# A change to a kernel

A Trainium2 kernel in Tile. Each change is traced through the code before it is run; then its result is given, and at the end why.

## The inputs

From the reference program:

~~~python
D_MODEL = 1024
BATCH = 1
SEQ = 512
DEPTH = 2
GRID_W = 64
CTX_LEN = 256
N_EVEN = (DEPTH + 1) // 2
N_ODD = DEPTH // 2
N_MOD = 6
ATT_WIDTH = D_MODEL // 2
HY_WIDTH = D_MODEL - ATT_WIDTH
ATT_V_DIM = 128
ATT_HEADS = ATT_WIDTH // ATT_V_DIM
ATT_QK_DIM = ATT_V_DIM // 2
Q_COLS = ATT_HEADS * 2 * ATT_QK_DIM
K_COLS = ATT_HEADS * 2 * ATT_QK_DIM
V_COLS = ATT_HEADS * ATT_V_DIM
KV_START = Q_COLS
HY_START = Q_COLS + K_COLS + V_COLS
HY_COLS = 3 * HY_WIDTH
IN_COLS = HY_START + HY_COLS
Q_BLOCK = 128
ROPE_BASE = 10000.0
HY_POS_EMB = 33
HY_FILTER_HIDDEN = 64
HY_SHORT_CONV = 3
HY_DECAY_TARGET = 1e-2
HY_FAST_DECAY_PCT = 0.3
HY_SLOW_DECAY_PCT = 1.5
HY_FILTER_STD = 0.005
POOL_WINDOWS = (2, 4, 8, 16)
POOL_GROUPS = len(POOL_WINDOWS)
POOL_GROUP_DIM = D_MODEL // POOL_GROUPS
D_FF = 4 * D_MODEL
NORM_EPS = 1e-6
SUBLN_EPS = 1e-5
LRU_WIDTH = D_MODEL
LRU_BLOCKS = 8
LRU_BLOCK_W = LRU_WIDTH // LRU_BLOCKS
CONV_W = 4
LRU_C = 8.0
MLA_HEADS = 8
QK_NOPE = 128
QK_ROPE = 64
def setup_inputs(seed=0):
    out = dict(first_inputs(seed))
    for name, value in second_inputs(seed + 1).items():
        if name != "x":
            out[name + "_2"] = value
    return out
def setup_inputs(seed=0):
    import zlib
    import numpy as np
    out = dict(_drawn_inputs(seed))
    spreads = {}
    factors = {'norm1_g': 3.292,
     'mix_b_out': 6.543,
     'lam_q1': 7.462,
     'lam_k1': 3.005,
     'lam_q2': 8.0,
     'lam_k2': 6.724,
     'subln_g': 5.003,
     'hy_conv_b': 8.0,
     'hy_pos_b1': 8.0,
     'hy_freq1': 8.0,
     'hy_pos_b2': 7.807,
     'hy_freq2': 8.0,
     'pool_scale': 4.847,
     'conv_b_2': 4.994,
     'lru_ba_2': 47.095,
     'lru_bx_2': 21.934,
     'q_norm_g_2': 8.0,
     'kv_norm_g_2': 8.0,
     'final_norm_g_2': 26.456}
    for name, (base, spread) in spreads.items():
        noise = np.random.default_rng([zlib.crc32(name.encode()), seed]).standard_normal(out[name].shape)
        drawn = base * np.exp(spread * noise) if base else spread * noise
        out[name] = jnp.asarray(drawn.astype(out[name].dtype))
    for name, factor in factors.items():
        out[name] = (out[name] * factor).astype(out[name].dtype)
    return out
~~~

## The kernel

This version passes the check below. Parts that the changes do not touch are left out, as marked.

~~~python
import math
from collections import deque
from contextlib import ExitStack
import numpy as np
import concourse.bass as bass
import concourse.tile as tile
from concourse import mybir
from concourse._compat import with_exitstack
F32 = mybir.dt.float32
F32R = mybir.dt.float32r
I32 = mybir.dt.int32
AF = mybir.ActivationFunctionType
# ... lines 13 to 16 left out
TC = 256
# ... lines 18 to 42 left out
def r(t):
    return t.bitcast(F32R)
# ... lines 45 to 50 left out
class Prog:
# ... lines 52 to 55 left out
        self.V, self.S, self.G, self.PE, self.SP = nc.vector, nc.scalar, nc.gpsimd, nc.tensor, nc.sync
# ... lines 57 to 62 left out
        self.ps_s = pool("pss", 2, space=PSUM)
# ... lines 64 to 68 left out
        self.parts = []
        self.pieces = []
        self.cur_h = self.cur_l = self.cur = 0
# ... lines 72 to 75 left out
        self.l_eng = self.V
# ... lines 77 to 79 left out
    def get(self):
        self.free -= 1
        assert self.free >= 0
        self.low = min(self.low, self.free)
        t = self.slot_p.tile([128, 512], F32, tag="slot", name="slot")
        self.live.add(id(t))
        return t
    def put(self, *ts):
        for t in ts:
            if isinstance(t, (tuple, list)):
                self.put(*t)
            else:
                self.live.remove(id(t))
                self.free += 1
    def pair(self):
        return self.get(), self.get()
    def ps(self):
        return self.ps_p.tile([128, 512], F32, tag="ps", name="ps")
# ... lines 98 to 104 left out
    def wpiece(self, label, w, k0, kc, n0, nc_, by_k=False, shift=None):
        src = w[k0:k0 + kc * 128, n0:n0 + nc_].rearrange("(k p) n -> p k n", p=128)
        parts = []
# ... lines 108 to 118 left out
    def ada_pieces(self, layer, half, which=(0, 1)):
        w = self.a["ada_w"][layer] if layer < 2 else self.a["w_ada_2"][layer - 2]
        for i in which:
            src = w[i * 512:(i + 1) * 512, half * 512:(half + 1) * 512].rearrange("(k p) n -> p k n", p=128)
            self.piece(f"ada{layer}.{half}", [((4, 512), src)], [("ada", None, (layer, half, i))])
    def _dma_to(self, idx):
        while self.dma_at <= min(idx, len(self.pieces) - 1):
            p = self.pieces[self.dma_at]
            raw = self.raw_p.tile([128, 2048], F32, tag="raw", name="raw")
            (shape, src), = p["srcs"]
            n = shape[0] * shape[1]
            p["raw"] = raw[:, 0:n].rearrange("p (a b) -> p a b", b=shape[1])
            p["idx"] = self.dma_at
            self.SP.dma_start(out=p["raw"], in_=src)
            self.dma_at += 1
    def _done_part(self, p):
        p["left"] -= 1
        if p["left"] == 0:
            self._dma_to(p["idx"] + RAW_BUFS)
    def _emit_h(self):
# ... lines 139 to 149 left out
        for k in range(0, kc, step):
            kk = min(step, kc - k)
# ... lines 152 to 156 left out
    def _emit_l(self):
# ... lines 158 to 163 left out
        elif kind == "w":
            W = Weights()
# ... lines 166 to 181 left out
    def _shift_pool(self, src, half):
        sh, acc = self.modv(1, 0), self.get()
        for g in range(2):
            for c in range(2):
                i = 2 * g + c
                o, k = acc[:, g * 256:(g + 1) * 256], half * 4 + i
                if c == 0:
                    self.V.tensor_scalar(o, src[:, i, :], sh[:, k:k + 1], None, op0=ALU.mult)
                else:
                    self.V.scalar_tensor_tensor(o, src[:, i, :], sh[:, k:k + 1], o, op0=ALU.mult, op1=ALU.add)
        self.pool_acc.append(acc)
    def _shift_step(self, src, layer, which, k0):
        sh = self.modv(layer, which)
        if k0 == 0:
            self.shift_acc = self.get()
        acc = self.shift_acc
        for i in range(src.shape[1]):
            k = k0 + i
            if k == 0:
                self.V.tensor_scalar(acc[:], src[:, i, :], sh[:, k:k + 1], None, op0=ALU.mult)
            else:
                self.V.scalar_tensor_tensor(acc[:], src[:, i, :], sh[:, k:k + 1], acc[:], op0=ALU.mult, op1=ALU.add)
    def _count_w(self, lo, hi):
        return sum(1 for _, part in self.parts[lo:hi] if part[0] == "w")
    def start_stream(self):
        self._dma_to(RAW_BUFS - 1)
    def prefetch(self, n_ahead):
        n = len(self.parts)
        while self.cur_h < n and self._count_w(self.cur, self.cur_h) < n_ahead + 1:
            if self.parts[self.cur_h][1][0] == "raw":
                break
            self._catch(self.cur_h)
            self._emit_h()
        while self.cur_l < self.cur_h and (
            self._count_w(self.cur, self.cur_l) < n_ahead or self.parts[self.cur_l][1][0] == "ada"
        ):
            self._emit_l()
    def _catch(self, i):
        while self.parts[i][0]["raw"] is None:
            assert self.cur_l < self.cur_h
            self._emit_l()
    def consume_raw(self, label):
        p, part = self.parts[self.cur]
        assert part[0] == "raw" and p["label"] == label, (p["label"], label)
        self.cur += 1
        self.cur_h = self.cur_l = self.cur
        return p
    def consume(self, label):
        while self.parts[self.cur][1][0] == "ada":
            if self.cur_l <= self.cur:
                self.cur_h = max(self.cur_h, self.cur + 1)
                while self.cur_l <= self.cur:
                    self._emit_l()
            self.cur += 1
        p, part = self.parts[self.cur]
        assert p["label"] == label, (p["label"], label)
        while self.cur_h <= self.cur:
            self._catch(self.cur_h)
            self._emit_h()
        while self.cur_l <= self.cur:
            self._emit_l()
        W = p["hl"].pop(id(part))
        self.cur += 1
        self.prefetch(self.look)
        return W
    def _ada_step(self, p, layer, half, i):
        raw = p["raw"]
        s = self.s_lat if layer < 2 else self.col("c_2", 0, 8)
        if i == 0:
            acc = self.ada_acc[layer, half] = self.get()
        else:
            acc = self.ada_acc[layer, half]
        for k in range(4):
            sc = s[:, i * 4 + k:i * 4 + k + 1]
            if i == 0 and k == 0:
                self.V.tensor_scalar(acc[:], raw[:, k, :], sc, None, op0=ALU.mult)
            else:
                self.V.scalar_tensor_tensor(acc[:], raw[:, k, :], sc, acc[:], op0=ALU.mult, op1=ALU.add)
        if i == 1:
            del self.ada_acc[layer, half]
            self.ada_sums(acc, half)
            self.pending.append((layer, half))
    def ada_sums(self, acc, half):
        t = self.get()
        self.V.transpose(out=t[:], in_=acc[:])
        self.put(acc, t)
        self.V.tensor_reduce(self.ada_r[:, half * 16:(half + 1) * 16], t[:].rearrange("p (b i) -> p b i", i=32),
                             axis=AX.X, op=ALU.add)
    def flush_into(self, out, src):
        x = src.rearrange("p (c q) -> p q c", q=4)
        for q in range(4):
            self.PE.matmul(out, lhsT=self.sel[:, 96 - 32 * q:224 - 32 * q], rhs=x[:, q, :], start=(q == 0), stop=(q == 3))
    def flush(self, layer):
        todo = [h for lay, h in self.pending if lay == layer]
        self.pending = [e for e in self.pending if e[0] != layer]
        while todo:
            half, n = todo[0], 1
            while n < len(todo) and todo[n] == half + n:
# ... lines 280 to 282 left out
            ps = self.ps_s.tile([128, 512], F32, tag="pss", name="pss")
            self.flush_into(ps[:, 0:4 * n], self.ada_r[:, half * 16:(half + n) * 16])
            b = self.col("ada_b", layer * 48, 48) if layer < 2 else self.col("b_ada_2", (layer - 2) * 48, 48)
            cs = slice(half * 4, (half + n) * 4)
            self.V.tensor_tensor(self.mod[layer][:, cs], ps[:, 0:4 * n], b[:, cs], op=ALU.add)
# ... lines 288 to 292 left out
    def col(self, name, off=0, n=1):
        at = COL_AT[name] + off
        return self.cols[:, at:at + n]
    def mm3(self, out, w, x, start, stop):
        (wh, wl), (xh, xl) = w, x
        self.PE.matmul(out, lhsT=wh, rhs=xh, start=start, stop=False)
        self.PE.matmul(out, lhsT=wl, rhs=xh, start=False, stop=False)
        self.PE.matmul(out, lhsT=wh, rhs=xl, start=False, stop=stop)
    def gemm(self, label, x, n_tiles, evac, outer=0, looks=None):
# ... lines 302 to 304 left out
        if outer:
# ... lines 306 to 310 left out
            pss = [self.ps() for _ in ws]
            for k in range(kc):
                for n, (i, j) in enumerate(((0, 0), (1, 0), (0, 1))):
                    for ps, w in zip(pss, ws):
                        self.PE.matmul(ps[:], lhsT=w[k][i], rhs=xs[k][j], start=(k == 0 and n == 0),
                                       stop=(k == kc - 1 and n == 2))
            for m, (ps, w) in enumerate(zip(pss, ws)):
# ... lines 318 to 336 left out
    def steps(self, gen):
        def step():
            if next(gen, self) is not self:
# ... lines 340 to 344 left out
    def gemm1(self, label, xs):
        self.tick()
        w = self.consume(label)
        ps = self.ps()
        for k, x in enumerate(xs):
# ... lines 350 to 352 left out
    def split(self, src, dst=None, n=T, eng=None):
        h, l = dst or self.pair()
        self.S.copy(r(h)[:, 0:n], src)
        (eng or self.V).tensor_tensor(r(l)[:, 0:n], src, h[:, 0:n], op=ALU.subtract)
        return h, l
    def stat_new(self):
        return dict(acc=None, last=None)
    def stat_add(self, st, x, n=T, last=False, scale=1.0, eng=None):
# ... lines 361 to 364 left out
        elif st["acc"] is None:
            st["acc"] = sq
        else:
            (eng or self.G).tensor_tensor(st["acc"][:, 0:n], st["acc"][:, 0:n], sq[:, 0:n], op=ALU.add)
# ... lines 369 to 383 left out
    def bcast(self, y, nt, pool=None, tag="ps"):
        bc = (pool or self.ps_p).tile([128, 512], F32, tag=tag, name=tag)
        for t in range(nt):
            self.PE.transpose(bc[:, t * 128:(t + 1) * 128], y[:, t:t + 1].to_broadcast([128, 128]), self.ident[:])
        return bc
    def stat_ms(self, st, width, eps, n=T):
        nt = n // 128
        ms = None
        for s in (st["acc"], st["last"]):
            if s is None:
                continue
            ps = self.ps_s.tile([128, 512], F32, tag="pss", name="pss")
            for t in range(nt):
                self.PE.matmul(ps[:, t:t + 1], lhsT=s[:, t * 128:(t + 1) * 128], rhs=self.ones[:, 0:1],
# ... lines 398 to 412 left out
    def head_x(self, k):
        hl = self.pair()
        x, g = self.x[k], self.head_g[:, k:k + 1]
        self.S.activation(r(hl[0])[:], x[:], AF.Copy, scale=g)
        self.gx.append(hl)
        for i in range(max(k - 1, 0), k if k < 7 else 8):
            h, l = self.gx[i]
            self.V.scalar_tensor_tensor(r(l)[:], self.x[i][:], self.head_g[:, i:i + 1], h[:], op0=ALU.mult, op1=ALU.subtract)
    def head(self, chain, gs, sh, evac):
        PE, V = self.PE, self.V
        look, self.look = self.look, 0
        ws = [self.consume("head") for _ in range(4)]
        self.look = look
        pss = [self.ps() for _ in range(4)]
        def group(ks):
            for k in ks:
                w, x = ws[k // 2][k % 2], self.gx[k]
                for n, (i, j) in enumerate(((0, 0), (1, 0), (0, 1))):
                    for m, ps in enumerate(pss):
                        PE.matmul(ps[:], lhsT=w[i][:, m * 128:(m + 1) * 128], rhs=r(x[j])[:], start=(k == 0 and n == 0),
# ... lines 433 to 438 left out
        ps = self.ps_s.tile([128, 512], F32, tag="pss", name="pss")
        for m in range(4):
            PE.matmul(ps[:, m:m + 1], lhsT=self.shift_acc[:, m * 128:(m + 1) * 128], rhs=self.ones[:, 0:1], start=True, stop=True)
# ... lines 442 to 445 left out
        bp = self.bcast(y, 4, self.ps_s, "pss")
# ... lines 447 to 449 left out
        l_eng, self.l_eng = self.l_eng, self.G
        A = self.norm_mod(self.x, bc, gs, sh, each=lambda k: self.prefetch(k // 2 + 1) if k % 2 else None)
        self.l_eng = l_eng
        for m, ps in enumerate(pss):
# ... lines 454 to 457 left out
        return A
    def norm_chain(self, st):
        return lambda: self.rsqrt(self.stat_ms(st, D, 1e-6), 4)
    def norm_mod(self, xs, bc, gs, sh, n=T, free=False, each=None):
        out = []
        pend = None
        for k, x in enumerate(xs):
            t, y = self.get(), self.get()
            hl = self.pair()
            self.V.tensor_tensor(t[:, 0:n], x[:, 0:n], bc[:, 0:n], op=ALU.mult)
            if sh is None:
                self.S.activation(r(hl[0])[:, 0:n], t[:, 0:n], AF.Copy, scale=gs[:, k:k + 1])
                self.V.tensor_scalar(y[:, 0:n], t[:, 0:n], gs[:, k:k + 1], None, op0=ALU.mult)
            else:
                self.S.activation(r(hl[0])[:, 0:n], t[:, 0:n], AF.Identity, scale=gs[:, k:k + 1], bias=sh[:, k:k + 1])
                self.G.tensor_scalar(y[:, 0:n], t[:, 0:n], gs[:, k:k + 1], sh[:, k:k + 1], op0=ALU.mult, op1=ALU.add)
# ... lines 474 to 476 left out
            pend = (y, hl)
# ... lines 478 to 480 left out
            out.append(hl)
# ... lines 482 to 488 left out
    def _norm_l(self, t, hl, n):
        self.V.tensor_tensor(r(hl[1])[:, 0:n], t[:, 0:n], hl[0][:, 0:n], op=ALU.subtract)
        self.put(t)
    def gain(self, name, layer, i, g=None, width=8):
        t = self.const.tile([128, width], F32, name=name)
        sc = self.modv(layer, i)
        if g is None:
            self.V.tensor_scalar(t[:], sc, 1.0, None, op0=ALU.add)
        else:
            self.V.scalar_tensor_tensor(t[:], sc, 1.0, g, op0=ALU.add, op1=ALU.mult)
        return t
    def sin_red(self, x, out, P, tmp, quarter=False):
        V = self.V
        k = tmp[0:P, :]
        V.tensor_scalar(k, x, float(1.0 / (2 * math.pi)), 0.25 if quarter else 0.0, op0=ALU.mult, op1=ALU.add)
        yield
        V.tensor_scalar(k, k, MAGIC, None, op0=ALU.add)
        V.tensor_scalar(k, k, MAGIC, None, op0=ALU.subtract)
        src = x
        yield
        for c in PI_C:
            V.scalar_tensor_tensor(out, k, -c, src, op0=ALU.mult, op1=ALU.add)
            src = out
            yield
        if quarter:
            V.tensor_scalar(out, out, float(np.float32(math.pi / 2)), None, op0=ALU.add)
        V.tensor_scalar(out, out, PI_CLAMP, -PI_CLAMP, op0=ALU.min, op1=ALU.max)
        self.S.activation(out, out, AF.Sin)
        yield
# ... lines 518 to 523 stand in the diff
            self.ada_pieces(0, 4, (i,))
        units = [(0, 5 + u // 2, (u % 2,)) for u in range(10)]
        for i in range(8):
            self.wpiece("qh", w, 0, 8, 1152 + 256 * i, 256 if i < 7 else 128)
            for _ in range((1, 2, 2, 2, 2, 1, 0, 0)[i]):
                self.ada_pieces(*units.pop(0))
        for i in range(4):
            self.wpiece("mo", a["mix_w_out"][0], 0, 8, 256 * i, 256)
        self.inter(self.mlp_plan(0), [(0, 10), (0, 11)] + [(1, h) for h in range(12)], lead=4, tail=6)
        seq = [lambda: self.piece("pw", [((8, 256), a["pool_w"][0].rearrange("g (c p) d -> p (g c) d", p=128))],
                                  [("w", (slice(4 * i, 4 * i + 4), slice(0, 256)), ("pool", i)) for i in range(2)])]
        seq += self.mlp_plan(1)
        self.inter(seq, [(2, h) for h in range(12)], lead=5, tail=6)
        for l in range(2):
            w = a["w_in"][l]
            seq = []
            lw = a["lru_w"][l]
            lru = lambda i: self.piece("lru", [((8, 128), lw[:, i * 1024:(i + 1) * 1024].rearrange("p (a b) -> p a b", b=128))],
                                       [("w", (slice(0, 8), slice(0, 128)), None)])
            qkv = lambda i: self.piece("qkv", [((10, 128), a["w_qkv"][l][i].rearrange("p (a b) -> p a b", b=128))],
                                       [("w", (slice(0, 6), slice(0, 128)), None), ("w", (slice(6, 10), slice(0, 128)), "flat")])
# ... lines 545 to 558 left out
    def inter(self, seq, adas, lead=0, tail=0):
        n = len(seq) - lead - tail
        units = [(l, h, (i,)) for l, h in adas for i in range(2)]
        put = 0
        for i, f in enumerate(seq):
            f()
            if i >= lead:
                want = len(units) if i - lead >= n - 1 else (i - lead + 1) * len(units) // max(1, n)
                while put < want:
                    self.ada_pieces(*units[put])
                    put += 1
    def mlp_plan(self, layer):
        w1, w2 = self.a["mlp_w1"][layer], self.a["mlp_w2"][layer]
        g1 = lambda c: [lambda i=i: self.wpiece("w1", w1, 0, 8, 1024 * c + 256 * i, 256) for i in range(4)]
        g2 = lambda c: [lambda i=i: self.wpiece("w2", w2, 1024 * c, 8, 256 * i, 256) for i in range(4)]
        return self.head_pieces(w1, (layer, 3)) + g1(0)[2:] + g1(1) + g2(0) + g1(2) + g2(1) + g1(3) + g2(2) + g2(3)
# ... lines 575 to 602 left out
    def setup(self):
        nc, a, c = self.nc, self.a, self.const
        self.cols = c.tile([128, NCOLS], F32, name="cols")
        self.SP.dma_start(out=self.cols[:], in_=a["cols"])
# ... lines 607 to 612 left out
        self.sel = c.tile([128, 224], F32, name="sel")
        self.ada_r = c.tile([128, 192], F32, name="ada_r")
        self.mod = [c.tile([128, 48], F32, name=f"mod{l}") for l in range(4)]
        self.s2 = c.tile([128, 8, 2], F32, name="s2")
        self.S.activation(self.s2[:, :, 0], self.col("c", 0, 8), AF.Silu)
        self.S.activation(self.s2[:, :, 1], self.col("c_ctx", 0, 8), AF.Silu)
        self.s_lat = c.tile([128, 8], F32, name="s_lat")
        self.V.tensor_copy(self.s_lat[:], self.s2[:, :, 0])
# ... lines 621 to 631 left out
    def split_put(self, t, eng=None):
        hl = self.split(t[:], eng=eng)
        self.put(t)
        return hl
    def hyena_filter(self, hd, w3):
        a, V, S, G, SP = self.a, self.V, self.S, self.G, self.SP
        dec, taps = self.hy_dec, []
        for i in range(4):
            pss = [self.ps_s.tile([128, 512], F32, tag="pss", name="pss") for _ in range(2)]
            ts = slice(i * 128, (i + 1) * 128)
            for j in range(2):
                self.mm3(pss[j][:], (r(hd[0])[:, ts], r(hd[1])[:, ts]), (r(w3[j][0])[:], r(w3[j][1])[:]), True, True)
# ... lines 644 to 649 left out
            G.tensor_tensor(h0[:], h0[:], h1[:], op=ALU.subtract)
            taps.append((sm, h0))
            self.put(h1, dec[i])
            if i == 3:
                plain = lambda w: [self.load_rows(a["hy_plain"][w, e], SP) for e in range(2)]
                tabs = plain(0)
            yield
        self.put(hd, w3)
        SC = 2.0 / 1024.0
        for w in range(2):
            hs = [self.split_put(t[w], G) for t in taps]
            tab = [self.split_put(t, G) for t in tabs]
            for g in range(2):
                gs = [slice(s * 256 + g * 128, s * 256 + (g + 1) * 128) for s in range(2)]
                pss = [self.ps_s.tile([128, 512], F32, tag="pss", name="pss") for _ in range(2)]
                for e, ps in enumerate(pss):
# ... lines 666 to 673 left out
                if w == 0:
                    V.scalar_tensor_tensor(hi[:], pe[:], SC, o[:], op0=ALU.mult, op1=ALU.subtract)
# ... lines 676 to 684 left out
                yield
    def hyena_hidden(self, z, w1, w2, w3):
        V, S, PE, r64 = self.V, self.S, self.PE, self.r64
        hd = z[0:33, :]
        for i, (w, K) in enumerate(((w1, 33), (w2, 64))):
            ps = self.ps_s.tile([128, 512], F32, tag="pss", name="pss")
            PE.matmul(ps[0:64, :], lhsT=w[0:K, :], rhs=hd, start=True, stop=True)
            x, o, tmp = self.get(), self.get(), self.get()
            V.tensor_scalar(x[0:64, :], ps[0:64, :], r64[0:64, 2 * i:2 * i + 1], r64[0:64, 2 * i + 1:2 * i + 2],
                            op0=ALU.add, op1=ALU.mult)
            yield
            yield from self.sin_red(x[0:64, :], o[0:64, :], 64, tmp)
            self.put(x, tmp, z)
            z, hd = o, o[0:64, :]
        h, l = self.hy_hd
        S.copy(r(h)[0:64, :], hd)
        V.tensor_tensor(r(l)[0:64, :], hd, h[0:64, :], op=ALU.subtract)
        self.put(z)
        for i in range(2):
            h, l = self.hy_w3[i]
            S.copy(r(h)[0:64, :], w3[i][0:64, :])
# ... lines 706 to 741 stand in the diff
            G.memset(t[64:128, :], 0.0)
        cx = [cxt[k // 2][:, k % 2 * TC:(k % 2 + 1) * TC] for k in range(8)]
        self.conv3_setup()
        gg, sh = c.tile([128, 8, 2], F32, name="gg"), c.tile([128, 8, 2], F32, name="sh")
        b1 = c.tile([128, 8], F32, name="b1")
# ... lines 747 to 776 stand in the diff
            gc.append(p)
# ... lines 778 to 784 stand in the diff
                    x = (r(gx[k][0])[:, ts], r(gx[k][1])[:, ts])
# ... lines 786 to 821 stand in the diff
                    sq = (st if i < 4 else stc)["acc"]
                    PE.matmul(ps[:, i:i + 1], lhsT=sq[:, i % 4 * 128:(i % 4 + 1) * 128], rhs=self.ones[:, 0:1], start=True, stop=True)
                self.put(st["acc"], stc["acc"])
                V.tensor_scalar(ms[:, 0:6], ps[:, 0:6], 1.0 / D, 1e-6, op0=ALU.mult, op1=ALU.add)
                y = self.rsqrt(ms, 6)
        bp, rb = self.bcast(y, 4, self.ps_s, "pss"), self.get()
        S.copy(rb[:], bp[:])
        bp, rc = self.bcast(y[:, 4:6], 2, self.ps_s, "pss"), self.get()
        S.copy(rc[:, 0:TC], bp[:, 0:TC])
        self.vt = []
        def out(i):
            t = self.get()
            S.activation(t[:], pss[i][:], AF.Copy, scale=y[:, i:i + 1])
# ... lines 835 to 855 stand in the diff
            t, p = self.get(), self.get()
            G.tensor_tensor(cx[k], cx[k], rc[:, 0:TC], op=ALU.mult)
            S.activation(r(p)[:, 0:TC], cx[k], AF.Identity, scale=gg[:, k, 1:2], bias=sh[:, k, 1:2])
            G.tensor_scalar(t[:, 0:TC], cx[k], gg[:, k, 1:2], sh[:, k, 1:2], op0=ALU.mult, op1=ALU.add)
            V.tensor_tensor(r(p)[:, TC:2 * TC], t[:, 0:TC], p[:, 0:TC], op=ALU.subtract)
            AC.append(p)
# ... lines 862 to 867 stand in the diff
    def v_shift(self):
        V, G, S = self.V, self.G, self.S
        acc = [self.get(), self.get()]
        for k in range(8):
            for c, o in enumerate(acc):
                if k == 0:
                    V.tensor_scalar(o[:], self.vw[k][:], self.sh[:, k, c:c + 1], None, op0=ALU.mult)
                else:
                    V.scalar_tensor_tensor(o[:], self.vw[k][:], self.sh[:, k, c:c + 1], o[:], op0=ALU.mult, op1=ALU.add)
            self.put(self.vw[k])
            if k % 2:
                yield
        for c, o in enumerate(acc):
            ps = self.ps_s.tile([128, 512], F32, tag="pss", name="pss")
            self.PE.matmul(ps[:], lhsT=self.ones[:], rhs=o[:], start=True, stop=True)
            V.tensor_tensor(o[:], ps[:], self.bv[:], op=ALU.add)
        self.put(self.bv)
        self.VV = [None] * 6
        yield
        for i, t in enumerate(self.vt):
            G.tensor_tensor(t[:], t[:], acc[i // 4][:], op=ALU.add)
            self.VV[(i + 2) % 6] = self.split_put(t, G if i % 2 else V)
            if i % 2:
                yield
        self.put(acc)
    def lam_setup(self):
        r64 = self.r64
        pr = self.const.tile([64, 2], F32, name="lampr")
        for i in range(2):
            self.V.tensor_tensor(pr[:, i:i + 1], r64[0:64, 4 + 2 * i:5 + 2 * i], r64[0:64, 5 + 2 * i:6 + 2 * i], op=ALU.mult)
        ps = self.ps_s.tile([128, 512], F32, tag="pss", name="pss")
        self.PE.matmul(ps[:, 0:2], lhsT=self.ones[0:64, :], rhs=pr[:], start=True, stop=True)
# ... lines 900 to 902 left out
        self.V.scalar_tensor_tensor(self.neglam[:], e[:, 1:2], -LAM_INIT, e[:, 0:1], op0=ALU.add, op1=ALU.subtract)
    def layer0(self):
        a, V, S, PE, G = self.a, self.V, self.S, self.PE, self.G
        c = self.const
        A, AC = self.start()
        rope = self.rope1
        vs, filt = self.v_shift(), self.filt
        bin_ = lambda j: self.col("mix_b_in", j, 1)
        acs = [(r(t)[:, 0:TC], r(t)[:, TC:2 * TC]) for t in AC]
        axs = [(r(h)[:], r(l)[:]) for h, l in A]
        def gemm1(label):
            return self.gemm1(label, axs)
        Q = {}
# ... lines 916 to 919 left out
        self.l_eng = V
        KL, KC = [], []
        for j in range(4):
            w = self.consume("k")
            ps, pc = self.ps(), self.ps()
            for k in range(8):
                self.mm3(ps[:], w[k], axs[k], k == 0, k == 7)
            for k in range(8):
                self.mm3(pc[:, 0:TC], w[k], acs[k], k == 0, k == 7)
            self.put(w.tiles)
            a = self.rope(ps, bin_(4 + j), rope)
            t = self.get()
            rows = [(slice(64 * e, 64 * e + 64), slice(64 - 64 * e, 128 - 64 * e), slice(e * TC, (e + 1) * TC)) for e in range(2)]
            for own, _, cs in rows:
                S.activation(r(t)[own, cs], pc[own, 0:TC], AF.Identity, bias=bin_(4 + j)[own, :])
            self.tick()
            for own, rest, cs in rows:
# ... lines 937 to 944 stand in the diff
        self.l_eng = G
        self.U, self.X0 = [None] * 4, [None] * 4
        att = [None] * 4
        hold = {}
        def fill(kind, j):
            ps = gemm1("qh")
            if kind == "q":
                return lambda: zq(j, ps)
            if kind == "x1":
                return lambda: hold.__setitem__(j, self.conv3(ps, 4 + j))
            if kind == "x0":
                return lambda: self.X0.__setitem__(j, self.conv3(ps, j))
            def product():
                v, u, u1 = self.conv3(ps, 8 + j), self.get(), hold.pop(j)
                G.tensor_tensor(u[:, 0:256], u1[:, 0::2], v[:, 0::2], op=ALU.mult)
                G.tensor_tensor(u[:, 256:512], u1[:, T - 1::-2], v[:, T - 1::-2], op=ALU.mult)
                self.put(v, u1)
                self.U[j] = u
            return product
        prev, pend, after, outs = None, None, None, {}
        def combine():
            sc, W, wc, j, qi = pend
            W.append(self.combine1(sc, wc, qi % 2))
            return (W, wc, j, qi // 2) if qi % 2 else prev
        for s in range(16):
# ... lines 970 to 974 left out
            sc = self.scores1(Q[j], KL[j], KC[j], qi)
# ... lines 976 to 979 left out
            pend = (sc, W, wc, j, qi)
# ... lines 981 to 992 left out
            next(vs, None)
            next(filt, None)
# ... lines 995 to 1016 left out
        after = fill("x0", 3)
        self.put(A)
# ... lines 1019 to 1021 left out
        wm = [self.consume("mo") for _ in range(4)]
        self.l_eng = V
# ... lines 1024 to 1029 left out
        pm = [self.ps() for _ in range(4)]
        def part(k, y, first, last):
            for n, (i, e) in enumerate(((0, 0), (1, 0), (0, 1))):
                for ps, w in zip(pm, wm):
                    PE.matmul(ps[:], lhsT=w[k][i], rhs=r(y[e])[:], start=(first and n == 0), stop=(last and n == 2))
# ... lines 1035 to 1038 left out
        V.tensor_tensor(gb[:], self.col("mix_b_out", 0, 8), self.modv(0, 2), op=ALU.mult)
        hyo = self.hy_inverse()
        for k, x in enumerate(self.xs0):
            G.tensor_scalar(x[:], x[:], gb[:, k:k + 1], 0.0, op0=ALU.add, op1=ALU.add)
        self.look = 4
        self.prefetch(4)
# ... lines 1045 to 1055 left out
        self.head_begin(self.gain("g2_0", 0, 4, self.col("norm2_g", 0, 8)))
# ... lines 1057 to 1062 left out
        for m, (ps, w) in enumerate(zip(pm, wm)):
# ... lines 1064 to 1070 left out
    def split_half(self, src, p):
        self.S.copy(r(p)[:, 0:TC], src)
        self.V.tensor_tensor(r(p)[:, TC:2 * TC], src, p[:, 0:TC], op=ALU.subtract)
    def stack(self, a, dup=False):
        out = []
        for e in range(2):
            rows, rest = slice(64 * e, 64 * e + 64), slice(64 - 64 * e, 128 - 64 * e)
            h = self.get()
            self.S.copy(r(h)[rows, :], a[rows, :])
            if dup:
                l = self.get()
                self.V.tensor_tensor(r(l)[rows, :], a[rows, :], h[rows, :], op=ALU.subtract)
                self.S.copy(r(h)[rest, :], a[rows, :])
                self.V.tensor_tensor(r(l)[rest, :], a[rows, :], h[rows, :], op=ALU.subtract)
                out.append((h, l))
            else:
                self.V.tensor_tensor(r(h)[rest, :], a[rows, :], h[rows, :], op=ALU.subtract)
# ... lines 1088 to 1093 left out
    def rope(self, ps, bias, tab, own=False):
        t, sw, a = ps if own else self.get(), self.get(), self.get()
        if own:
            pass
# ... lines 1098 to 1107 left out
    def conv3_setup(self):
        self.cwb = self.const.tile([128, 36], F32, name="cwb")
        for t in range(3):
            cs = slice(12 * t, 12 * t + 12)
            self.V.tensor_tensor(self.cwb[:, cs], self.col("hy_conv_w", 12 * t, 12), self.col("mix_b_in", 12, 12), op=ALU.mult)
        self.V.tensor_tensor(self.cwb[:, 12:24], self.cwb[:, 12:24], self.col("hy_conv_b", 0, 12), op=ALU.add)
    def conv3(self, ps, j):
        taps = []
        for t in (1, 0, 2):
            p = self.get()
            n = t * 12 + j
            self.S.activation(p[:], ps[:], AF.Identity, scale=self.col("hy_conv_w", n, 1), bias=self.cwb[:, n:n + 1])
# ... lines 1120 to 1125 left out
    def scores1(self, q, kl, kc, qi):
        V, S, PE = self.V, self.S, self.PE
        pss, psc = [self.ps(), self.ps()], self.ps()
        qs = slice(qi * 128, (qi + 1) * 128)
        mx, nm, sm = self.small(4, "mx"), self.small(2, "nm"), self.small(4, "sums")
        for cpt in range(2):
            for i in range(2):
                PE.matmul(pss[cpt][:], lhsT=r(q[cpt][i])[:, qs], rhs=r(kl[cpt])[:], start=(i == 0), stop=(i == 1))
            V.reduce_max(mx[:, cpt:cpt + 1], pss[cpt][:], axis=AX.X)
        for cpt in range(2):
            cs = slice(cpt * TC, (cpt + 1) * TC)
            for i in range(2):
                PE.matmul(psc[:, cs], lhsT=r(q[cpt][i])[:, qs], rhs=r(kc)[:, cs], start=(i == 0), stop=(i == 1))
        V.reduce_max(mx[:, 2:4], psc[:].rearrange("p (c n) -> p c n", n=TC), axis=AX.X)
# ... lines 1140 to 1143 left out
        for cpt in (1, 0):
            cs = slice(cpt * TC, (cpt + 1) * TC)
            S.activation(P[cpt][:], pss[cpt][:], AF.Exp, bias=nm[:, cpt:cpt + 1], scale=0.125, accum_out=sm[:, cpt:cpt + 1])
            S.activation(pc[:, cs], psc[:, cs], AF.Exp, bias=nm[:, cpt:cpt + 1], scale=0.125, accum_out=sm[:, 2 + cpt:3 + cpt])
        return P, pc, sm
    def combine1(self, sc, wc, e):
        V, S = self.V, self.S
        P, pc, sm = sc
# ... lines 1152 to 1156 left out
        V.tensor_scalar(pc[:, TC:2 * TC], pc[:, TC:2 * TC], rc[:, 1:2], None, op0=ALU.mult)
        V.scalar_tensor_tensor(P[0][:], P[0][:], rc[:, 0:1], P[1][:], op0=ALU.mult, op1=ALU.add)
        V.scalar_tensor_tensor(wc[:, e * TC:(e + 1) * TC], pc[:, 0:TC], rc[:, 0:1], pc[:, TC:2 * TC], op0=ALU.mult, op1=ALU.add)
        self.put(P[1], pc)
        return P[0]
    def trans1(self, W, wc):
        pts = []
        for b in range(0, 6, 2):
            pt = self.ps() if b == 4 else self.ps_s.tile([128, 512], F32, tag="pss", name="pss")
            for i in range(2):
                for e in range(2):
                    bb = b + i
                    src = wc[:, e * TC + bb * 128:e * TC + (bb + 1) * 128] if bb < 2 else W[e][:, (bb - 2) * 128:(bb - 1) * 128]
                    self.PE.transpose(pt[:, i * TC + e * 128:i * TC + (e + 1) * 128], src, self.ident[:])
# ... lines 1171 to 1177 left out
    def sub_l(self, src, h, eng=None):
        l = self.get()
        (eng or self.V).tensor_tensor(r(l)[:], src[:], h[:], op=ALU.subtract)
# ... lines 1181 to 1183 left out
    def pv1(self, wts, VV, prev, outs, att):
        _, _, j, half = prev
        if half == 0:
# ... lines 1187 to 1189 left out
        ds = slice(j * 128, (j + 1) * 128)
        for b in range(6):
            h, l = wts[b // 2]
            cs = slice(b % 2 * TC, (b % 2 + 1) * TC)
            self.mm3(po[:, 0:TC], (r(VV[b][0])[:, ds], r(VV[b][1])[:, ds]), (r(h)[:, cs], r(l)[:, cs]), b == 0, b == 5)
        self.S.copy(o[:, half * TC:(half + 1) * TC], po[:, 0:TC])
        self.put(wts)
        if half == 1:
            self.subln(outs.pop(j), att, j)
    def subln(self, o, att, j):
        st = self.stat_new()
        self.stat_add(st, o[:])
        if not hasattr(self, "subg"):
            self.subg = self.const.tile([128, 1], F32, name="subg")
            self.V.tensor_scalar(self.subg[:], self.col("subln_g"), 1.0 - LAM_INIT, None, op0=ALU.mult)
        def one():
            y = self.rsqrt(self.stat_ms(st, 128, 1e-5), 4)
            def two():
                att[j] = self.norm_mod([o], self.bcast(y, 4, self.ps_s, "pss"), self.subg, None, free=True)[0]
            self.defer(two, 2)
        self.defer(one, 3)
    def hy_load(self):
        self.hy_tab = [self.load_rows(self.a["hy_sym"][w], self.SP) for w in range(2)]
# ... lines 1213 to 1215 left out
    def hy_ut(self):
        self.hy_u = []
        for i in range(4):
            pt = self.ps()
            for j in range(4):
                self.PE.transpose(pt[:, j * 128:(j + 1) * 128], self.U[j][:, i * 128:(i + 1) * 128], self.ident[:])
            self.hy_u.append(self.split(pt[:]))
        self.hy_tab = [self.split_put(t) for t in self.hy_tab]
    def hy_pair(self, g, w):
        pss = []
        if w == 1:
            for f in (2 * g, 2 * g + 1):
                self.hy_k[f] = [self.load_rows(self.spec[f][w][:], self.SP) for w in range(2)]
        for e in range(2):
            tab = self.hy_tab[w ^ e]
            ps = self.ps()
            for s in range(2):
                gs = slice(s * 256 + g * 128, s * 256 + (g + 1) * 128)
# ... lines 1234 to 1237 left out
        X[w], X[3 - w] = self.pair()
        self.S.copy(o[:], pss[1][:])
        self.V.tensor_tensor(X[w][:], pss[0][:], o[:], op=ALU.add)
        self.V.tensor_tensor(X[3 - w][:], pss[0][:], o[:], op=ALU.subtract)
        self.put(o)
    def hy_mult(self, g, i):
        V, X = self.V, self.hy_x[g]
        (Kr, Ks), xr, xs = self.hy_k[2 * g + i], X[2 * i], X[2 * i + 1]
        t, yr = self.pair()
# ... lines 1247 to 1250 left out
        V.tensor_tensor(yr[:], yr[:], t[:], op=ALU.subtract)
# ... lines 1252 to 1254 left out
    def hy_sums(self, g):
        Y, ts = self.hy_x[g], []
        for i, k, op in ((0, 3, ALU.add), (1, 2, ALU.add), (0, 3, ALU.subtract), (1, 2, ALU.subtract)):
# ... lines 1258 to 1261 left out
        for n, (t, h) in enumerate(ts):
            self.hy_p[n].append((h, self.sub_l(t, h, self.V if n < 2 else self.G)))
            self.put(t)
    def hy_inverse(self):
        V, G, P = self.V, self.G, self.hy_p
        C, Sn = self.hy_tab
        out = []
        for j in range(4):
            js = slice(j * 128, (j + 1) * 128)
            ps = self.ps()
            for e in range(2):
                n = 0
                for g in range(2):
                    for x, w in ((P[2 * e], (C, Sn)[e]), (P[2 * e + 1], (Sn, C)[e])):
                        gs = slice(g * 256, (g + 1) * 256)
# ... lines 1277 to 1289 left out
    def mlp(self, layer, final=False):
        V, S = self.V, self.S
# ... lines 1292 to 1299 left out
        def evac(hid, ps, bias=None):
# ... lines 1301 to 1306 left out
            hl = self.pair()
# ... lines 1308 to 1311 left out
        A = self.head(self.norm_chain(self.st), self.head_g, self.modv(layer, 3), lambda m, t, b: evac(h0, t, b))
# ... lines 1313 to 1347 left out
        a, G = self.a, self.G
# ... lines 1349 to 1355 left out
    def layer1(self):
        V, S = self.V, self.S
# ... lines 1358 to 1360 left out
        A = self.gx
# ... lines 1362 to 1368 left out
        self.l_eng = self.G
        for half in range(2):
# ... lines 1371 to 1383 left out
                        pr = self.ps_s.tile([128, 512], F32, tag="pss", name="pss")
# ... lines 1385 to 1396 left out
        for half in range(2):
# ... lines 1398 to 1422 left out
        self.l_eng = V
# ... lines 1424 to 1427 left out
        V, S, a = self.V, self.S, self.a
        self.SP.dma_start(out=self.misc[:], in_=a["cst"][:, 512:514])
        pi, pf, ang, tmp = (self.get() for _ in range(4))
        self.SP.dma_start(out=pi.bitcast(I32)[:], in_=a["positions_2"][0:1, :].to_broadcast([128, 512]))
# ... lines 1432 to 1443 left out
        self.G.dma_start(out=self.identr[:], in_=a["cst"][:, 0:128])
        self.G.dma_start(out=self.mask[:], in_=a["cst"][:, 128:512])
# ... lines 1446 to 1455 left out
    def hybrid(self, l):
        V, S, PE, G = self.V, self.S, self.PE, self.G
# ... lines 1458 to 1478 left out
        A = self.head(chain, self.head_g, self.modv(layer, 0), evac_dn)
# ... lines 1480 to 1555 left out
        heads, parts = {}, {}
# ... lines 1557 to 1617 left out
                pt = self.ps() if b % 2 else self.ps_s.tile([128, 512], F32, tag="pss", name="pss")
# ... lines 1619 to 1663 left out
        parts[0] = self.consume("qkv"), self.consume("qkv")
# ... lines 1665 to 1742 left out
        def evac_g(ps, bias=None):
# ... lines 1744 to 1746 left out
        def evac_u(ps, bias=None):
# ... lines 1748 to 1754 left out
        A = self.head(self.norm_chain(st), self.head_g, self.modv(layer, 3),
# ... lines 1756 to 1810 left out
def _constants():
    f32 = np.float32
    o = {}
    cst = np.zeros((128, 738), f32)
    cst[:, 610:642] = np.tile(np.eye(32), (4, 1))
# ... lines 1816 to 1831 left out
    two = lambda m: m.reshape(2, 128, 256).transpose(1, 0, 2).reshape(128, 512)
# ... lines 1833 to 1858 left out
def _layout(i):
    A = np.ascontiguousarray
# ... lines 1861 to 1871 left out
    parts = [blk(1024, 512), blk(0), blk(512, 512)]
# ... lines 1873 to 1901 left out
    data = _layout(inputs)
# ... lines 1903 to 1912 left out
~~~

## The check

Each version is built for the chip and then run in the instruction-level simulator with its race detector on. The run must end, and the outputs must be finite and agree with the reference within bounds. A version can fail by a data race, a semaphore race, a deadlock, NaN or inf, wrong values, a read of memory that it has not written, or a refusal by the build. The simulator fills memory that was never written with NaN and refuses most reads of bytes that still belong to an earlier tile. Tile gives a tile its slot at its first write; tiles of one tag take their slots in the order in which the code first writes them, while other ready work may be reordered; a deadlock over slots is found when the kernel is built.

## Change 1, to the kernel above

~~~diff
--- before.py
+++ after.py
@@ -518,6 +518,8 @@
     def plan(self):
         a = self.a
         w = a["mix_w"]
+        for i in range(2):
+            self.ada_pieces(0, i)
         self.wpiece("q", w, 0, 8, 512, 128)
         for i in range(2):
             self.wpiece("k", w, 0, 8, 640 + 256 * i, 256)
@@ -706,36 +708,66 @@
             V.tensor_tensor(r(l)[0:64, :], w3[i][0:64, :], h[0:64, :], op=ALU.subtract)
         self.put(w3)
         yield
+    def first_shift(self, sh):
+        V = self.V
+        for half in range(2):
+            acc = [self.get(), self.get()]
+            for i in range(2):
+                p = self.parts[self.cur][0]
+                self.cur_h = self.cur_l = self.cur = self.cur + 1
+                for kk in range(4):
+                    k = 4 * i + kk
+                    for c, o in enumerate(acc):
+                        sc, w = self.s2[:, k, c:c + 1], p["raw"][:, kk, :]
+                        if k == 0:
+                            V.tensor_scalar(o[:], w, sc, None, op0=ALU.mult)
+                        else:
+                            V.scalar_tensor_tensor(o[:], w, sc, o[:], op0=ALU.mult, op1=ALU.add)
+                    if kk == 3:
+                        self._done_part(p)
+                    yield
+            for c, o in enumerate(acc):
+                self.ada_sums(o, 2 * half + c)
+            yield
+            ps = self.ps_s.tile([128, 512], F32, tag="pss", name="pss")
+            self.flush_into(ps[:, 0:8], self.ada_r[:, 32 * half:32 * half + 32])
+            ks = slice(4 * half, 4 * half + 4)
+            for c in range(2):
+                V.tensor_tensor(sh[:, ks, c], ps[:, 4 * c:4 * c + 4], self.col("ada_b", 4 * half, 4), op=ALU.add)
+            yield
+    SIDE = [(7, 0), (0, 0), (0, 3), (0, 1), (0, 3), (0, 2), (0, 4), (0, 2)]
+    STRIPS = [(), (2, 3), (4,), (5,), (6,), (7,), (), ()]
     def start(self):
         a, V, S, G, PE, SP = self.a, self.V, self.S, self.G, self.PE, self.SP
         c = self.const
         self.r64 = c.tile([64, 8], F32, name="r64")
         w1 = c.tile([33, 64], F32, name="hw1")
         w2 = c.tile([64, 64], F32, name="hw2")
-        strips = {}
+        strips = [[self.get() for _ in range(4)] for _ in range(4)]
         xs, cxt, vw = [self.get() for _ in range(8)], [self.get() for _ in range(4)], [self.get() for _ in range(8)]
         z, w3 = self.get(), self.pair()
         self.bv, self.rope1 = self.get(), self.pair()
         two = lambda t: t[:].rearrange("p (k n) -> p k n", n=256)
-        def load_strips(which, p):
-            strips[which, p] = [self.get() for _ in range(4)]
-            for q, t in enumerate(strips[which, p]):
-                cs = slice(which * 1024 + p * 256, which * 1024 + (p + 1) * 256)
+        for p in range(4):
+            for q, t in enumerate(strips[p]):
+                cs = slice(1024 + p * 256, 1024 + (p + 1) * 256)
                 SP.dma_start(out=two(t), in_=a["ada_w"][0][q * 256:(q + 1) * 256, cs].rearrange("(k p) n -> p k n", p=128))
-        for p in range(4):
-            load_strips(1, p)
+            if p == 0:
+                SP.dma_start(out=self.r64[:], in_=a["rows64"])
+                SP.dma_start(out=w1[:], in_=a["hy_pos_w1"][0])
+                SP.dma_start(out=z[0:33, :], in_=a["zT"])
+                SP.dma_start(out=w2[:], in_=a["hy_pos_w2"][0])
+            if p == 3:
+                self._dma_to(1)
             for k in (2 * p, 2 * p + 1):
                 SP.dma_start(out=xs[k][:], in_=a["xT"][k * 128:(k + 1) * 128, :])
                 if k % 2 == 0:
                     SP.dma_start(out=two(cxt[p]), in_=a["ctxT"][k * 128:(k + 2) * 128, :].rearrange("(k p) n -> p k n", p=128))
                 SP.dma_start(out=vw[k][:], in_=a["mix_w"][k * 128:(k + 1) * 128, 0:512])
-            if p == 0:
-                SP.dma_start(out=self.r64[:], in_=a["rows64"])
-                SP.dma_start(out=w1[:], in_=a["hy_pos_w1"][0])
-                SP.dma_start(out=z[0:33, :], in_=a["zT"])
-                SP.dma_start(out=w2[:], in_=a["hy_pos_w2"][0])
-                for i in range(2):
-                    SP.dma_start(out=w3[i][0:64, :], in_=a["hy_pos_w3"][0][:, i * 512:(i + 1) * 512])
+            if p == 1:
+                self._dma_to(0)
+                SP.dma_start(out=self.sel[:], in_=a["cst"][:, 514:738])
+        self._dma_to(2)
         SP.dma_start(out=self.ident[:], in_=a["cst"][:, 0:128])
         self.hy_w3, self.hy_hd = [self.pair(), self.pair()], self.pair()
         for t in (*self.hy_w3[0], *self.hy_w3[1], *self.hy_hd):
@@ -747,30 +779,30 @@
         V.tensor_scalar(b1[:], self.col("ada_b", 8, 8), 1.0, None, op0=ALU.add)
         st, stc = self.stat_new(), self.stat_new()
         gx, gc, ws = [], [], []
-        hidden = self.hyena_hidden(z, w1, w2, w3)
-        def strip(which, k):
+        hidden, shift = self.hyena_hidden(z, w1, w2, w3), self.first_shift(sh)
+        def strip(k):
             if k % 2 == 0:
                 self.gps = self.ps_s.tile([128, 512], F32, tag="pss", name="pss")
             o = self.gps[:, k % 2 * 2:k % 2 * 2 + 2]
             for kk in range(8):
-                PE.matmul(o, lhsT=two(strips[which, k // 2][kk // 2])[:, kk % 2, k % 2 * 128:k % 2 * 128 + 128],
+                PE.matmul(o, lhsT=two(strips[k // 2][kk // 2])[:, kk % 2, k % 2 * 128:k % 2 * 128 + 128],
                           rhs=self.s2[:, kk, :], start=(kk == 0), stop=(kk == 7))
                 yield
             if k % 2:
-                self.put(strips[which, k // 2])
-            if which:
-                V.scalar_tensor_tensor(gg[:, k, :], o, b1[:, k:k + 1], self.col("norm1_g", k, 1).to_broadcast([128, 2]),
-                                       op0=ALU.add, op1=ALU.mult)
-            else:
-                V.tensor_scalar(sh[:, k, :], o, self.col("ada_b", k, 1), None, op0=ALU.add)
+                self.put(strips[k // 2])
+            V.scalar_tensor_tensor(gg[:, k, :], o, b1[:, k:k + 1], self.col("norm1_g", k, 1).to_broadcast([128, 2]),
+                                   op0=ALU.add, op1=ALU.mult)
+            inputs(k)
         def inputs(k):
-            hl, p, w = self.pair(), self.get(), self.pair()
+            hl, p, w, y = self.pair(), self.get(), self.pair(), self.get()
             S.activation(r(hl[0])[:], xs[k][:], AF.Copy, scale=gg[:, k, 0:1])
             V.scalar_tensor_tensor(r(hl[1])[:], xs[k][:], gg[:, k, 0:1], hl[0][:], op0=ALU.mult, op1=ALU.subtract)
             S.copy(r(w[0])[:], vw[k][:])
             G.tensor_tensor(r(w[1])[:], vw[k][:], w[0][:], op=ALU.subtract)
             S.activation(r(p)[:, 0:TC], cx[k], AF.Copy, scale=gg[:, k, 1:2])
-            V.scalar_tensor_tensor(r(p)[:, TC:2 * TC], cx[k], gg[:, k, 1:2], p[:, 0:TC], op0=ALU.mult, op1=ALU.subtract)
+            G.tensor_scalar(y[:, 0:TC], cx[k], gg[:, k, 1:2], 0.0, op0=ALU.mult, op1=ALU.add)
+            G.tensor_tensor(r(p)[:, TC:2 * TC], y[:, 0:TC], p[:, 0:TC], op=ALU.subtract)
+            self.put(y)
             self.stat_add(st, xs[k][:])
             self.stat_add(stc, cx[k], n=TC)
             gx.append(hl)
@@ -778,7 +810,7 @@
             ws.append(w)
         def groups(k, side):
             w = (r(ws[k][0])[:], r(ws[k][1])[:])
-            more = (None for g in side for _ in g)
+            more = (None for i in side for _ in strip(i))
             for i in range(6):
                 ts = slice(i % 4 * 128, (i % 4 + 1) * 128)
                 if i < 4:
@@ -786,36 +818,27 @@
                 else:
                     x = (r(gc[k])[:, ts], r(gc[k])[:, TC + i % 4 * 128:TC + (i % 4 + 1) * 128])
                 self.mm3(pss[i][:], x, w, k == 0, k == 7)
-                for _ in range(-(-8 * len(side) // 6)):
+                for _ in range(2 * len(side)):
                     next(more, None)
             for _ in more:
                 pass
             self.put(gx[k], gc[k], ws[k])
         for k in range(2):
-            for _ in strip(1, k):
+            for _ in strip(k):
                 pass
-            inputs(k)
         pss = [self.ps() for _ in range(6)]
-        SHIFTS = [(), (), (), (0,), (1, 2), (3,), (4, 5), (6, 7)]
         for k in range(8):
-            for _ in range(4):
-                next(hidden, None)
-            groups(k, ([strip(1, k + 2)] if k < 6 else []) + [strip(0, i) for i in SHIFTS[k]])
-            if k < 6:
-                inputs(k + 2)
-            if k in (1, 2, 3, 5):
-                load_strips(0, {1: 0, 2: 1, 3: 2, 5: 3}[k])
-            if k == 3:
-                self._dma_to(1)
+            for gen, n in zip((hidden, shift), self.SIDE[k]):
+                for _ in range(n):
+                    next(gen, None)
+            groups(k, self.STRIPS[k])
             if k == 5:
-                self._dma_to(2)
-                SP.dma_start(out=self.sel[:], in_=a["cst"][:, 514:738])
                 SP.dma_start(out=self.bv[:], in_=a["mix_b_in"][0:1, 1024:1536].to_broadcast([128, 512]))
                 for i in range(2):
                     SP.dma_start(out=self.rope1[i][:], in_=a["rope1"][i])
+                for i in range(2):
+                    SP.dma_start(out=w3[i][0:64, :], in_=a["hy_pos_w3"][0][:, i * 512:(i + 1) * 512])
                 self.hy_dec = [self.load_rows(a["decay"][i * 128:(i + 1) * 128, :], SP) for i in range(4)]
-                self.l_eng = G
-                self.prefetch(2)
             if k == 6:
                 ps, ms = self.ps_s.tile([128, 512], F32, tag="pss", name="pss"), self.small(8, "ms8")
                 for i in range(6):
@@ -835,21 +858,21 @@
             self.vt.append(t)
         for i in range(2):
             out(i)
+        A, AC = [], []
+        self.l_eng = G
         for k in range(8):
+            if k == 4:
+                for _ in shift:
+                    pass
+                self.prefetch(2)
+            t, hl = self.get(), self.pair()
             V.tensor_tensor(xs[k][:], xs[k][:], rb[:], op=ALU.mult)
-        self.put(rb)
-        for _ in hidden:
-            pass
-        self.filt = self.hyena_filter(self.hy_hd, self.hy_w3)
-        next(self.filt)
-        A, AC = [], []
-        for k in range(8):
-            t, hl = self.get(), self.pair()
             S.activation(r(hl[0])[:], xs[k][:], AF.Identity, scale=gg[:, k, 0:1], bias=sh[:, k, 0:1])
             G.tensor_scalar(t[:], xs[k][:], gg[:, k, 0:1], sh[:, k, 0:1], op0=ALU.mult, op1=ALU.add)
             V.tensor_tensor(r(hl[1])[:], t[:], hl[0][:], op=ALU.subtract)
             A.append(hl)
             self.put(t, xs[k])
+        self.put(rb)
         for i in range(2, 6):
             out(i)
         for k in range(8):
@@ -862,6 +885,9 @@
             self.put(t)
         self.put(rc)
         self.sh = sh
+        for _ in hidden:
+            pass
+        self.filt = self.hyena_filter(self.hy_hd, self.hy_w3)
         self.put(cxt)
         self.vw = vw
         return A, AC
@@ -937,8 +963,7 @@
                 V.scalar_tensor_tensor(r(t)[rest, cs], pc[own, 0:TC], bin_(4 + j)[own, :], t[own, cs], op0=ALU.add, op1=ALU.subtract)
             KC.append(t)
             next(vs)
-            if j < 3:
-                next(filt)
+            next(filt)
             self.defer(lambda a=a: KL.append(self.stack_put(a)))
         self.put(AC)
         self.lam_setup()
~~~

### Trace

1. Hunks in order.
 - `plan`: four ada pieces, layer 0, halves 0 and 1, two each, now stand ahead of "q". They use tag "raw", four [128,512] blocks each.
 - `first_shift`, `SIDE`, `STRIPS`: new generator. It touches slots, tag "pss", `ada_r` columns 0 to 63, and `sh`.
 - `start` loads: only the scale strips (16 slots) remain. `sel` and raw DMAs move earlier; `w3` moves to k == 5.
 - `strip`/`inputs`: `inputs(k)` is called at the end of `strip(k)`. The context low half goes to GpSimd through a new slot `y`.
 - `groups` and the main loop: new pacing.
 - Tail: `rb` multiply merged into the A loop. `shift` is drained at k == 4, `hidden` after the AC loop. The first `next(filt)` moves into `layer0`.

2. Is each raw piece loaded before `first_shift` reads it? `_dma_to(0)` runs at p == 1, `_dma_to(1)` at p == 3, then `_dma_to(2)`. So pieces 0, 1 and 2 have `raw` set. Piece 3: each ada piece has one part, so after kk == 3 of piece 0 `_done_part(p)` calls `_dma_to(0 + RAW_BUFS)`. The value of `RAW_BUFS` is left out; with three or more it covers piece 3. Pieces 1, 2 and 3 then bring in at least 4, 5 and 6, so "q" and the first "k" exist when `prefetch(2)` runs. The raw view is [128,4,512], so `p["raw"][:, kk, :]` is [128,512], equal to `o`.

3. Is the cursor right? Each trip sets `cur_h = cur_l = cur + 1`. After four pieces `cur` points to "q", and no `consume` or `prefetch` in the printed part of `start` comes before the drain at k == 4. The label assert in `consume` therefore meets "q".

4. Is the shift correct? Piece (half, i) holds rows 512i onward and columns 512·half onward of `ada_w[0]`. Block kk pairs with `s2[:, 4i+kk, c]`. `ada_sums(o, 2*half+c)` fills 16 columns at (2·half+c)·16, so half 1 fills 32 to 63. `flush_into` reads 32 columns, rearranged to 8 per q, into `ps[:, 0:8]`; columns 4c to 4c+3 go to `sh[:, ks, c]`, with bias column 4·half. The old strips read the same columns 0 to 1023, and `flush` uses the same grouping with n = 2. `ada_r` columns are rewritten by later layers; Tile tracks those reads. `ada_sums` puts `t` before its reduce, but no `get` stands between, and `put` only counts.

5. Who writes `sh` before its readers? Nexts of `shift` accumulate 3, 4, 7, 9, 13, 15 over k = 2 to 7. Each half takes ten: eight blocks, the sums, the flush. The half-0 flush is next 10, at k = 6. The A loop for k = 0 to 3 needs `sh[:, 0:4]`, which is written; at k == 4 the rest is drained, before `sh[:, 4]` is read. AC and `v_shift` are later. `sel` is loaded at p == 1, ahead of both flushes.

6. Do `gx`, `gc`, `ws` have entry k when `groups(k)` reads it? Strips 0 and 1 run ahead; k = 1 runs 2 and 3, k = 2 runs 4, and so on to k = 5 running 7. In `groups(1)` four nexts times six trips exceed the sixteen yields, and `for _ in more` finishes any rest. Appends occur in order 0 to 7, and `inputs(7)` ends before the statistics at k == 6.

7. PSUM. `gps` spans an even and the next odd strip. Is a third "pss" tile needed meanwhile? Strips 4 and 5 straddle shift next 4, which makes no tile; 6 and 7 straddle nexts 8 and 9, also none. The hidden tile comes at k = 0, after strips 0 and 1; flush tiles come at k = 6 or later. Within `gps`, the odd group's `start` clears bits over the bank, but the Trainium skill's PSUM page says data stays, and the even group has finished accumulating. Two buffers suffice.

8. Slot count, the pool size being unseen. Both versions reach 48 before the strips run. Old: after k = 2, with two shift strip groups loaded, 63 live. New: 48 − 8 strips + 3 hidden + 2 statistics + 10 inputs = 55 after k = 1; shift accumulators give 57; `inputs(4)` gives 62, and `y` or one square temporary makes 63. Later: 41 after the main loop and the statistics `put`; `rb`, `rc` and two `out` tiles give 45; the A loop nets +8; the shift accumulators and `rb` leave, giving 50; four more `out` make 54; AC reaches 62 with a transient of 63. No growth over the passing peak appears, so the `free >= 0` assert is not newly threatened.

9. Late `w3` and `hidden`. Who reads `w3` early? Seven nexts of `hidden` cover the first matmul and the first sine reduction (the length of `PI_C` is left out); even one layer more would not reach `w3`, as `SIDE` gives `hidden` no further next. The drain follows the k == 5 load, and the reads are rows 0:64, the rows loaded. `z`, `w1`, `w2` and `r64` load at p == 0.

10. `filt` now starts in the "k" loop: four nexts replace one plus three, so after j = 3 all four tap pairs and `tabs` exist as before. At j = 3 the running count before the call is three lower than the old one, plus three temporaries visible by name, then it levels. Lines in the body are left out.

11. New operands. `G.tensor_scalar(y...)` and `G.tensor_tensor(r(p)...)` read and write SBUF only (`cx`, `gg`, `y`, `p`), so the skill's bar on GpSimd touching PSUM is respected. `y` is written on 0:TC and read on 0:TC. The low half is scaled value minus the rounded high half, the same formula as the removed Vector line. Pool-to-Pool ordering between `y`'s write and read is a dependency that Tile tracks.

12. Waits by queue: every DMA on SP waits on releases whose readers stand earlier in the code (raw piece 3 behind piece 0's reads, `hy_dec` behind freed slots), provided `RAW_BUFS` is three or more. The merged A loop reads `rb` for all eight k before `put(rb)`, and `xs[k]` is put after its last read.

13. Weighing: no fault is met in the printed lines. The riskiest new access is the fourth raw piece, closed by `self._done_part(p)` at kk == 3; next is `sh[:, 4:8]`, closed by `for _ in shift` at k == 4. Residual risk lies in the unseen pool sizes and stream constants. The forecast is a pass.

Verdict before the run: it passes the check (chance of passing: 84 in 100).

### Result

The version passed the check.

## Why change 1 passed

A near version read memory that it had not written, or went out of bounds:

~~~text
RuntimeError: Attempt to read data for sbuf tensor hw2_122 (id: 22) accessed memory that's uninitialized
~~~

From that version to this one:

~~~diff
--- before.py
+++ after.py
@@ -736,5 +736,5 @@
                 V.tensor_tensor(sh[:, ks, c], ps[:, 4 * c:4 * c + 4], self.col("ada_b", 4 * half, 4), op=ALU.add)
             yield
-    SIDE = [(8, 0), (0, 0), (0, 3), (0, 1), (0, 3), (0, 2), (0, 4), (0, 2)]
+    SIDE = [(7, 0), (0, 0), (0, 3), (0, 1), (0, 3), (0, 2), (0, 4), (0, 2)]
     STRIPS = [(), (2, 3), (4,), (5,), (6,), (7,), (), ()]
     def start(self):
@@ -757,4 +757,5 @@
                 SP.dma_start(out=w1[:], in_=a["hy_pos_w1"][0])
                 SP.dma_start(out=z[0:33, :], in_=a["zT"])
+                SP.dma_start(out=w2[:], in_=a["hy_pos_w2"][0])
             if p == 3:
                 self._dma_to(1)
@@ -836,5 +837,4 @@
                 for i in range(2):
                     SP.dma_start(out=self.rope1[i][:], in_=a["rope1"][i])
-                SP.dma_start(out=w2[:], in_=a["hy_pos_w2"][0])
                 for i in range(2):
                     SP.dma_start(out=w3[i][0:64, :], in_=a["hy_pos_w3"][0][:, i * 512:(i + 1) * 512])
~~~

The place that could most easily break is the hidden generator running ahead of its inputs. In `hyena_hidden` the first layer yields once after its `V.tensor_scalar`. `sin_red` then yields twice before its loop, once per entry of `PI_C`, and once after the sine. The next resumption goes on to `PE.matmul(ps[0:64, :], lhsT=w[0:K, :], ...)` with `w2`.

The near version had `SIDE` starting `(8, 0)`, so that matmul was issued at k == 0, while `SP.dma_start(out=w2[:], ...)` stood in the `if k == 5` block. Its message names `hw2`, the tile behind `w2`, as uninitialized. Tile orders conflicting accesses to a tile as the code writes them, so a load written later cannot supply an earlier read.

The passing version closes this by loading `w2` at `p == 0`, before the generator exists. `(7, 0)` also takes one step fewer, which stops ahead of the second matmul only if `PI_C` has at least three entries. The message implies at most three entries in the unprinted `PI_C`. The load alone would suffice; the seven-step version with the late load was not run.

`w3` is still loaded at k == 5, but `hidden` is resumed only at k == 0 and in the final drain, so its reads follow that load. The deciding rule, written before read in code order, comes from the code and the message.

On a chip. No chip run of this version is shown, and a pass in the simulator leaves that open.

The trace in hindsight. The forecast was right. Step 9 decided it: it placed `w2` at p == 0 and showed that no further `hidden` step reaches `w3` before the drain. One step is partly false: step 8's totals after k == 4 of the merged A loop leave out the weight slots that `self.prefetch(2)` takes there, so they are too low and its "No growth over the passing peak" is not shown. The other recounts agree: 48 slots at the start, 63 after the old k = 2, ten shift steps per half, and totals of 9 by k = 5 and 13 by k = 6.

Steps 2 and 12 rested on the unseen `RAW_BUFS`, step 9's account of the seven steps on `PI_C`, and steps 8 and 10 on left-out slot lines. That weight tiles are slots is shown by `self.put(w.tiles)`. The result settles these doubts for the build and the simulated run.

To carry over. When generator steps are repaced or a load is moved, count the yields to the first read of each loaded tile and check that its DMA is written earlier in the code.
